# A change to a kernel

A Trainium2 kernel in Tile for eight cores. Each change is traced through the code before it is run; then its result is given, and at the end why.

## The inputs

From the reference program:

~~~python
D_MODEL = 1024
BATCH = 1
SEQ = 512
DEPTH = 1
GRID_W = 64
CTX_LEN = 256
F32 = jnp.float32
NORM_EPS = 1e-6
HG_HEADS = 4
HG_HEAD_DIM = 128
HG_WIDTH = HG_HEADS * HG_HEAD_DIM
HG_CHUNK = 32
HG_EXP_CLIP = 30.0
AT_HEADS = 8
AT_KV_HEADS = 2
AT_HEAD_DIM = 64
AT_GROUP = AT_HEADS // AT_KV_HEADS
AT_Q_BLOCK = 128
ROPE_THETA = 10000.0
HY_WIDTH = 512
HY_EMB_DIM = 33
HY_BANDS = (HY_EMB_DIM - 1) // 2
HY_FILTER_WIDTH = 64
HY_INNER = 2
HY_FAST_DECAY = 0.3
HY_SLOW_DECAY = 1.5
HY_TARGET = 1e-2
D_FF = 2816
SPLIT_SIZES = (HG_WIDTH, HG_WIDTH, HG_WIDTH, HG_WIDTH, HG_WIDTH,
               AT_HEADS * AT_HEAD_DIM, AT_KV_HEADS * AT_HEAD_DIM, AT_KV_HEADS * AT_HEAD_DIM,
               3 * HY_WIDTH, 3 * D_MODEL)
D_IN = sum(SPLIT_SIZES)
SPLIT_POINTS = tuple(sum(SPLIT_SIZES[:i + 1]) for i in range(len(SPLIT_SIZES) - 1))
kernel_name = "hybrid_dit_hgrn2_gqa_hyena_ctxprefix"
~~~

The reference program's inputs, by name, type and shape, before any split over the cores:

~~~text
x: bfloat16 [1, 512, 1024]
c: bfloat16 [1, 1024]
ctx: bfloat16 [1, 256, 1024]
c_ctx: bfloat16 [1024]
w_ada: bfloat16 [1, 1024, 6144]
b_ada: bfloat16 [1, 6144]
g_pre_mix: bfloat16 [1, 1024]
g_post_mix: bfloat16 [1, 1024]
g_pre_ffn: bfloat16 [1, 1024]
g_post_ffn: bfloat16 [1, 1024]
w_in: bfloat16 [1, 1024, 7936]
hg_lower_bounds: bfloat16 [1, 2, 512]
hg_norm: bfloat16 [1, 128]
q_norm: bfloat16 [1, 64]
k_norm: bfloat16 [1, 64]
hy_conv_w: bfloat16 [1, 3, 1536]
hy_conv_b: bfloat16 [1, 1536]
hy_w1: bfloat16 [1, 33, 64]
hy_b1: bfloat16 [1, 64]
hy_wi: bfloat16 [1, 2, 64, 64]
hy_bi: bfloat16 [1, 2, 64]
hy_freq: bfloat16 [1, 64]
hy_w_last: bfloat16 [1, 64, 1024]
hy_bias: bfloat16 [1, 512]
w_oa: bfloat16 [1, 512, 1024]
w_ob: bfloat16 [1, 512, 1024]
w_oc: bfloat16 [1, 512, 1024]
w_out: bfloat16 [1, 1024, 1024]
w_up: bfloat16 [1, 1024, 5632]
ffn_conv_w: bfloat16 [1, 3, 5632]
ffn_conv_b: bfloat16 [1, 5632]
w_down: bfloat16 [1, 2816, 1024]
~~~

## The kernel

This version passes the check below. Parts that the changes do not touch are left out, as marked.

~~~python
import math
import ml_dtypes
import numpy as np
import concourse.bass as bass
from concourse import mybir
F32 = mybir.dt.float32
BF = mybir.dt.bfloat16
U8 = mybir.dt.uint8
AF = mybir.ActivationFunctionType
OP = mybir.AluOpType
GROUPS = [list(range(8))]
EPS = 1e-6
L = 512
ds = bass.ds
def input_shard_spec():
    c8 = ("core_a", "core_b", "hbm")
    return {
        "w_oa": (None, None, c8),
        "w_ob": (None, None, c8),
        "w_oc": (None, None, c8),
        "w_down": (None, c8, None),
    }
def _tables():
# ... lines 24 to 41 left out
    dft = np.stack([np.cos(ang), np.sin(ang)], axis=1)
# ... lines 43 to 45 left out
    col = np.tile(np.arange(64), rows).astype(np.float32)
# ... lines 47 to 89 left out
def kernel(tc, ins, outs, dbg=None):
    nc = tc.nc
    T = {k: nc.inline_tensor(v, name="tab_" + k) for k, v in _tables().items()}
# ... lines 93 to 101 left out
    ):
        def S(name, shape, dt=BF):
            return sb.tile(list(shape), dt, name=name)
        def temps(tag, bufs):
            return lambda name, shape, dt=BF: wk.tile(list(shape), dt, name=name, tag=tag, bufs=bufs)
        VH, VT, VY = temps("th", 4), temps("ta", 5), temps("ty", 4)
        def banks(tag, bufs):
            return lambda shape, dt=F32: psp.tile(list(shape), dt, name=tag, tag=tag, bufs=bufs)
        PA, PS, PC = banks("pa", 2), banks("ps", 2), banks("pc", 2)
        PB = lambda shape, dt=F32: PS([128, 1024], F32)
        def gather(dst, src_, stream, whole=None):
            with tc.collective(
                replica_groups=GROUPS, shared_outs=[dst if whole is None else whole], sems=1, stream=stream
            ) as cc:
                n = cc.remote_dma_broadcast_einops(dst, src_, remote_sem=cc.sems[0], repeat="R p f -> S p R f")
                cc.wait_inc(cc.sems[0], n, acquire=[dst if whole is None else whole])
        def dump(name, ap):
            if dbg is not None:
                dbg(nc, name, ap)
        ident = S("ident", [128, 128])
        VA = S("VA", [16, 128])
        VB = S("VB", [10, 128])
        VB2 = S("VB2", [28, 128])
        vh = S("vh", [128, 28], F32)
        VC = S("VC", [4, 64])
        VC2 = S("VC2", [17, 64])
        VD = S("VD", [8, 384])
# ... lines 129 to 135 left out
        wxv = S("wxv", [128, 8, 128])
# ... lines 137 to 143 left out
        cf = S("cf", [128, 12 + 128], F32)
        wl = S("wl", [64, 2, 64])
        decay = S("decay", [128, 4, 64], F32)
        cb = S("cb", [128, 512 + 1024])
        dft = S("dft", [128, 4, 2, L])
# ... lines 149 to 161 left out
        def load(out_, in_, lag=2):
            d = sp.dma_start(out=out_, in_=in_)
            if len(big) >= lag:
                tc.add_manual_dep(
                    d.ins,
                    big[-lag].ins.name,
                    mybir.DependencyInfo(mybir.DependencyClass.Sync, mybir.DependencyReason.DATA),
                    reason="few loads in flight",
                )
            big.append(d)
# ... lines 172 to 187 left out
        def win(out_, col, n):
            load(out_, w_in[:, :, ds(col, n)])
# ... lines 190 to 222 left out
        win(wxv[:, :, 0:64], pid * 64 + 3840, 64)
        win(wxv[:, :, 64:128], pid * 64 + 4352, 64)
        for g in range(3):
            win(wg[:, :, g, :], pid * 128 + 4864 + 1024 * g, 128)
# ... lines 227 to 250 left out
        dve.memset(epst[:], EPS)
        PSc = S("PSc", [128, 4, 257], F32)
        pe_ = PSc[:].rearrange("p (a b) c -> p a b c", b=2)
        dve.memset(pe_[:, :, 0, 256:257], 1.0)
        dve.memset(pe_[:, :, 1, 0:1], 1.0)
        zero1 = S("zero1", [128, 1], F32)
        dve.memset(zero1[:], 0.0)
        perm = cb[:, 0:512].rearrange("p (a b) -> p a b", a=4)
        sel = cb[:, 512:1536].rearrange("p (j g b) -> p j g b", j=2, g=4)
        quarter = S("quarter", [128, 4, 128])
        pool.memset(quarter[:], 0.0)
        for g in range(4):
            pool.memset(quarter[:, g, 32 * g : 32 * g + 32], 1.0)
        gate = [None]
        inphase = []
        def order(inst, after):
            tc.add_manual_dep(
                inst.ins,
                after.ins.name,
                mybir.DependencyInfo(mybir.DependencyClass.NoSync, mybir.DependencyReason.DATA),
                reason="table",
            )
        def phase(setname):
            g = act.preload_act_table_set(setname)
            for i_ in inphase:
                order(g, i_)
            inphase.clear()
            inphase.append(g)
            gate[0] = g
        def ACT(*a, **k):
            r = act.activation(*a, **k)
            if gate[0] is not None:
                order(r, gate[0])
            inphase.append(r)
            return r
        def sigmoids(f, k, z):
            n_ = z.shape[-1]
            t_ = wk.tile([128, 2, 256], F32, name="tnh", tag="ty", bufs=4)
            tv_ = t_[:] if len(z.shape) == 3 else t_[:, 0, :]
            ACT(tv_, z, AF.Tanh, scale=0.5)
            dve.tensor_scalar(f, tv_, 0.5, 0.5, OP.mult, OP.add)
            act.activation(k, tv_, AF.Identity, bias=half[:], scale=-0.5)
        def rstd_from(out_ap, in_ap, n):
            ACT(out_ap, in_ap, AF.Ln, bias=epst[0 : out_ap.shape[0], :], scale=1.0 / n)
            ACT(out_ap, out_ap, AF.Exp, scale=-0.5)
        gate[0] = g0
        inphase.append(g0)
        with tc.high_priority():
# ... lines 299 to 313 left out
            for g in range(2):
# ... lines 315 to 320 left out
                else:
                    act.copy(xt[:, g], b[:])
            def xgather(g):
                gather(xa[:, g].rearrange("p r k t -> p r (k t)"), xt[:, g].rearrange("p k t -> p (k t)"), "x%d" % g, xa[:, g])
            xgather(0)
        with tc.high_priority():
            bk = PA([128, 16], BF)
            pe.transpose(bk[:], VA[:], ident[0:16, 0:16])
            src = S("src", [128, 8, 2])
            ACT(src[:].rearrange("p k s -> p s k"), bk[:].rearrange("p (s k) -> p s k", s=2), AF.Silu)
            bk = PA([128, 10], BF)
            pe.transpose(bk[:], VB[:, :], ident[0:10, 0:10])
            vb = S("vb", [128, 10], F32)
            dve.tensor_copy(vb[:], bk[:])
            b = PA([128, 4])
            for j in range(2):
                for k in range(8):
# ... lines 338 to 341 left out
            modi = dve.tensor_tensor(
                mod[:],
                b[:].rearrange("p (j s) -> p j s", s=2),
                vb[:, 8:10].unsqueeze(2).to_broadcast([128, 2, 2]),
                OP.add,
            )
            mall = S("mall", [128, 16, 2], F32)
            gather(mall[:].rearrange("p (r j) s -> p r (j s)", r=8), mod[:].rearrange("p j s -> p (j s)"), "ada", mall[:])
        modp = S("modp", [128, 4], F32)
        pi = pool.tensor_copy(modp[:], mod[:].rearrange("p j s -> p (j s)"))
        with tc.high_priority(), tc.issue_after(pi.ins):
            xgather(1)
        gs1 = S("gs1", [128, 8, 2], F32)
        with tc.high_priority():
            dve.scalar_tensor_tensor(
                gs1[:], mall[:, 8:16, :], 1.0, vb[:, 0:8].unsqueeze(2).to_broadcast([128, 8, 2]), OP.add, OP.mult
            )
            hx = S("hx", [128, 8, 768])
            for k in range(8):
                xk = xa[:, k // 4, :, k % 4, :]
                lastd = dve.tensor_scalar(
                    hx[:, k, 0:512].rearrange("p (r t) -> p r t", r=8),
                    xk[:, :, 0:64],
                    gs1[:, k, 0:1],
                    mall[:, k, 0:1],
                    OP.mult,
                    OP.add,
                )
                xc_ = hx[:, k, 512:768].rearrange("p (r t) -> p r t", r=8)
                if k % 2:
                    act.activation(xc_, xk[:, :, 64:96], AF.Identity, bias=mall[:, k, 1:2], scale=gs1[:, k, 1:2])
                else:
                    pool.tensor_scalar(xc_, xk[:, :, 64:96], gs1[:, k, 1:2], mall[:, k, 1:2], OP.mult, OP.add)
        dump("hx", hx[:])
        def proj(out_ap, lhs, rhs):
            for k in range(8):
                pe.matmul(out_ap, lhs(k), rhs(k), start=k == 0, stop=k == 7)
        own = lambda k: hx[:, k, ds(th * 256, 256)]
        oth = lambda k: hx[:, k, ds(256 - th * 256, 256)]
        ctxr = lambda k: hx[:, k, 512:768]
        allx = lambda k: hx[:, k, 0:512]
        bk = PC([128, 4], BF)
        order(pe.transpose(bk[0:64, 0:4], VC[:, :], ident[0:4, 0:4]), lastm)
        vc = S("vc", [64, 4], F32)
        order(dve.tensor_copy(vc[:], bk[0:64, 0:4]), modi)
        frs = S("frs", [64, 1], F32)
        dve.tensor_scalar(frs[:], vc[:, 3:4], 1.0 / (2 * math.pi), None, OP.mult)
        order(dve.tensor_copy(hw1[:], hw1b[:]), modi)
        order(dve.tensor_copy(hwi[:], hwib[:]), modi)
        MAGIC = 12582912.0
        hall = S("hall", [64, 8, 64])
        curs = [zT[:]]
        def fstep(j):
            cur = curs[0]
            b = PC([64, 64])
            pe.matmul(b[:], hw1[:] if j == 0 else hwi[:, j - 1, :], cur, start=True, stop=True)
            y = wk.tile([64, 64], F32, name="fy", tag="fy", bufs=2)
            yi = dve.tensor_scalar(y[:], b[:], vc[:, j : j + 1], frs[:], OP.add, OP.mult)
            kf = wk.tile([64, 64], F32, name="fk", tag="fk", bufs=1)
            dve.tensor_scalar(kf[:], y[:], MAGIC, MAGIC, OP.add, OP.subtract)
            dve.tensor_tensor(y[:], y[:], kf[:], OP.subtract)
            h_ = S("fh%d" % j, [64, 64], F32 if j < 2 else BF)
            ACT(h_[:], y[:], AF.Sin, scale=2 * math.pi * (1 - 1e-6))
            curs[0] = h_[:]
            if j == 2:
                gather(hall[:], curs[0], "filt")
        for j in range(3):
            fstep(j)
# ... lines 410 to 412 left out
        def alt(tile_ap, m, lo, hi, slot_stride=256):
            base = tile_ap[:, 0, lo:hi]
            return bass.AP(
                base.tensor, base.offset, [list(base.ap[0]), [2 * m, (hi - lo) // (2 * m)], [slot_stride + m, 2], [1, m]]
            )
        b = PA([128, 2, 256])
        for g in range(2):
            proj(b[:, g, :], lambda k: w5[:, k, 1 + g, :], own)
        sigmoids(Tf[:], Kt[:], b[:])
        b = PC([128, 2, 256])
        for g in range(2):
            proj(b[:, g, :], lambda k: w5[:, k, 1 + g, :], ctxr)
        fc = VH("fc", [128, 2, 256], F32)
        kc = VH("kc", [128, 2, 256], F32)
        sigmoids(fc[:], kc[:], b[:])
        bq = PA([128, 256])
        proj(bq[:], lambda k: w5[:, k, 0, :], own)
        q0 = S("q0", [128, 256])
        dve.tensor_copy(q0[:], bq[:])
        dve.tensor_tensor(Qt[:, 0, :], bq[:], Tf[:, 1, :], OP.mult)
        dve.tensor_tensor(Qt[:, 1, :], bq[:], Tf[:, 0, :], OP.mult)
        K0 = S("K0", [128, 256])
        dve.tensor_tensor(K0[:], Kt[:, 0, :], Kt[:, 1, :], OP.add)
        AT = S("AT", [128, 6, 256])
        atdiag = bass.AP(AT[:].tensor, AT[:].offset, [list(AT[:].ap[0]), [384, 2], [1, 128]])
        b = PA([128, 2, 128])
        for c in range(2):
            pe.matmul(b[:, c, :], K0[:, c * 128 : c * 128 + 128], q0[:, c * 128 : c * 128 + 128], start=True, stop=True)
        dve.tensor_copy(atdiag, b[:])
        Tms = [Tf]
        def level(l):
            Tm = Tms[0]
            m = 1 << l
            nb = 256 // m
            if l < 7:
                b = PA([128, 2, 128])
                for c in range(2):
                    for e in range(2):
                        pe.matmul(
                            b[:, c, :].rearrange("p (a e m) -> p a e m", e=2, m=m)[:, :, e, :],
                            Kt[:, 1 - e, c * 128 : c * 128 + 128],
                            Qt[:, e, c * 128 : c * 128 + 128].rearrange("p (a e m) -> p a e m", e=2, m=m)[:, :, e, :],
                            start=True,
                            stop=True,
                        )
            else:
                b = PA([128, 2, 128])
                pe.matmul(b[:, 0, :], Kt[:, 0, 0:128], Qt[:, 1, 128:256], start=True, stop=True)
                pe.matmul(b[:, 1, :], Kt[:, 1, 128:256], Qt[:, 0, 0:128], start=True, stop=True)
            kv = alt(Kt[:], m, 0, 256)
            qv = alt(Qt[:], m, 0, 256)
            t0 = Tm[:, 0, 0:1]
            pstep = list(t0.ap[0])
            kt_in = bass.AP(t0.tensor, t0.offset + 1, [pstep, [2, nb // 2], [nb - 1, 2], [0, m]])
            qt_in = bass.AP(t0.tensor, t0.offset + nb + 1, [pstep, [2, nb // 2], [-nb - 1, 2], [0, m]])
            dve.tensor_tensor(qv, qv, qt_in, OP.mult)
            if l < 7:
                pool.tensor_tensor(kv, kv, kt_in, OP.mult)
                dve.copy_predicated(
                    atdiag, mask[:, l, :].unsqueeze(1).to_broadcast([128, 2, 128]), b[:]
                )
                Tn = S("T%d" % (l + 1), [128, 2, nb // 2], F32)
                tv = Tm[:].rearrange("p s (a e) -> p s a e", e=2)
                dve.tensor_tensor(Tn[:], tv[:, :, :, 0], tv[:, :, :, 1], OP.mult)
                Tms[0] = Tn
            else:
                act.copy(AT[:, 0, 128:256], b[:, 0, :])
                act.copy(AT[:, 1, 0:128], b[:, 1, :])
        level(0)
        b = PC([128, 256])
        proj(b[:], lambda k: w5[:, k, ds(2 - th, 1), :].rearrange("p a c -> p (a c)"), oth)
        fo = VH("fo", [128, 256], F32)
        ko = VH("ko", [128, 256], F32)
# ... lines 486 to 504 left out
        t1 = PS([128, 2, 512])
# ... lines 506 to 515 left out
        v2 = S("v2", [128, 15], F32)
        wx0 = S("wx0", [128, 5], F32)
        act.copy(v2[:], bk[:, 0:15])
        act.copy(wx0[:], bt[:])
        hyd, qn, kn = (v2[:, i : i + 1] for i in (12, 13, 14))
        kn8 = S("kn8", [128, 1], F32)
        act.mul(kn8[:], kn, 0.125)
        proj(bkx, lambda k: wkx[:, k, :], allx)
        level(1)
        proj(bqa, lambda k: w5[:, k, 4, :], own)
        proj(bkc, lambda k: wkx[:, k, 0:64], ctxr)
        level(2)
        bz = PC([128, 256])
        proj(bz[:], lambda k: w5[:, k, 3, :], own)
        zs = S("zs", [128, 256], F32)
        ACT(zs[:], bz[:], AF.Silu)
# ... lines 532 to 535 left out
        act.mul(kz[:, 0:512], bkx[0:64, :], kn8[0:64, :])
        z0 = S("z0", [128, 514])
        h2_ = slice(64, 128)
        dve.memset(z0[h2_, 0:514:513], 0.0)
        dve.tensor_copy(z0[h2_, 1:513], bkx[h2_, :])
        sqq = VT("sqq", [128, 256])
        sqk = VT("sqk", [64, 768])
        act.activation(sqq[:], bqa, AF.Square)
        act.activation(sqk[:, 0:512], bkx[0:64, :], AF.Square)
        act.mul(kz[:, 512:768], bkc, kn8[0:64, :])
        act.activation(sqk[:, 512:768], bkc, AF.Square)
        qzr = VT("qzr", [128, 2, 256])
        for s in range(2):
            dve.tensor_tensor(qzr[:, s, :], qz[:], ropeq[:, s, :], OP.mult)
        kzr = VT("kzr", [64, 2, 512])
        for s in range(2):
            dve.tensor_tensor(kzr[:, s, :], kz[:, 0:512], ropek[:, s, :], OP.mult)
        level(3)
        vall = S("vall", [128, 6, 192])
        def vt(i2):
            b = PC([128, 2, 192])
            for i in range(2):
                t0 = (i2 * 2 + i) * 128
                for k in range(8):
                    pe.matmul(b[:, i, :], hx[:, k, t0 : t0 + 128], wv[:, k, :], start=k == 0, stop=k == 7)
            act.copy(vall[:, 2 * i2 : 2 * i2 + 2, :], b[:])
        vt(0)
        level(4)
        bsq = t2[:, 1, 0:256]
        pe.matmul(bsq, bones[:], sqq[:], start=True, stop=True)
        t3 = PS([128, 1024])
        pe.matmul(t3[:, 0:512], ones[0:64, :], sqk[:, 0:512], start=True, stop=True)
        pe.matmul(t3[:, 512:768], ones[0:64, :], sqk[:, 512:768], start=True, stop=True)
        rq = VT("rq", [128, 256], F32)
        rk = S("rk", [128, 768], F32)
        rstd_from(rq[:], bsq, 64)
        rstd_from(rk[:], t3[:, 0:768], 64)
        vt(1)
        level(5)
        t4 = PS([128, 2, 512])
        for s in range(2):
            pe.matmul(t4[:, 0, 0:256], perm[:, s, :], qzr[:, s, :], start=s == 0, stop=s == 1)
        qrT = S("qrT", [128, 256])
        dve.tensor_tensor(qrT[:], t4[:, 0, 0:256], rq[:], OP.mult)
        krT = S("krT", [128, 768])
        t5 = PS([128, 1024])
        for s in range(2):
            pe.matmul(t5[:, 0:512], perm[0:64, 2 + s, :], kzr[:, s, :], start=s == 0, stop=s == 1)
        pe.matmul(t5[:, 512:768], perm[0:64, 2, :], kz[:, 512:768], start=True, stop=True)
        dve.tensor_tensor(krT[:], t5[:, 0:768], rk[:], OP.mult)
        vt(2)
        vtok = vall[:, :, 0:128]
        zb = zero1[:].to_broadcast([128, 256])
        def scan_suffix(slot, f):
            dve.tensor_tensor_scan(PSc[:, slot, 0:256][:, ::-1], f[:, ::-1], zb, 1.0, OP.mult, OP.add)
        def scan_prefix(slot, f):
            dve.tensor_tensor_scan(PSc[:, slot, 1:257], f, zb, 1.0, OP.mult, OP.add)
        scan_suffix(0, fc[:, 0, :])
        scan_prefix(1, fc[:, 1, :])
        scan_suffix(2, fo[:])
        scan_prefix(3, fo[:])
        Kc = S("Kc", [128, 2, 256])
        Ko = S("Ko", [128, 2, 256])
        pool.tensor_tensor(Kc[:, 0, :], kc[:, 0, :], PSc[:, 0, 1:257], OP.mult)
        pool.tensor_tensor(Kc[:, 1, :], kc[:, 1, :], PSc[:, 1, 0:256], OP.mult)
        pool.tensor_tensor(Ko[:, 0, :], ko[:], PSc[:, 2, 1:257], OP.mult)
        pool.tensor_tensor(Ko[:, 1, :], ko[:], PSc[:, 3, 0:256], OP.mult)
        cq = S("cq", [128, 2], F32)
        dve.scalar_tensor_tensor(
            cq[:], tht[:, ::-1], PSc[:, 2, 0:1], tht[:], OP.mult, OP.add
        )
        level(6)
        b = PC([128, 4, 128])
        for i in range(4):
            pe.matmul(b[:, i, :], hall[:, 2 * i : 2 * i + 2, :].rearrange("a r t -> a (r t)"), wl[:].rearrange("a g c -> a (g c)"), start=True, stop=True)
        hf = VY("hf", [128, 4, 2, 64], F32)
        for g in range(2):
            dve.tensor_tensor(hf[:, :, g, :], b[:, :, g * 64 : g * 64 + 64], decay[:], OP.mult)
        hsd = S("hsd", [128, 4, 2, 64])
        dve.tensor_tensor(hsd[:, :, 0, :], hf[:, :, 0, :], hf[:, :, 1, :], OP.add)
        dve.tensor_tensor(hsd[:, :, 1, :], hf[:, :, 0, :], hf[:, :, 1, :], OP.subtract)
        kr_ = S("kfr", [128, 4, 64], F32)
        ki_ = S("kfi", [128, 2, 4, 64], F32)
        level(7)
        mneg = S("mneg", [128, 4], F32)
        psm = S("psm", [128, 4], F32)
        PT = S("PT", [128, 4, 6, 128])
        pbf = [VT("pbf", [128, 768]) for t in range(4)]
        bm = S("bm", [128, 256])
        stiles = {}
        def score(t):
            i, j = t // 2, t % 2
            hp = slice(64 * j, 64 * j + 64)
            st = PS([128, 1024])
            lhs = qrT[hp, i * 128 : i * 128 + 128]
            pe.matmul(st[:, 0:512], lhs, krT[hp, 0:512], start=True, stop=True)
            pe.matmul(st[:, 512:768], lhs, krT[hp, 512:768], start=True, stop=True)
            stiles[t] = st
        def soft(t):
            st = stiles[t]
            dve.reduce_max(mneg[:, t : t + 1], st[:, 0:768], axis=mybir.AxisListType.X, negate=True)
            ACT(pbf[t][:], st[:, 0:768], AF.Exp, bias=mneg[:, t : t + 1], accum_out=psm[:, t : t + 1])
            dve.reciprocal(psm[:, t : t + 1], psm[:, t : t + 1])
        def ptr(t):
            i, j = t // 2, t % 2
            b = PA([128, 6, 128], BF)
            for c in range(6):
                pe.transpose(b[:, c, :], pbf[t][:, c * 128 : c * 128 + 128], ident[:])
            if t % 2:
                act.copy(PT[:, t], b[:])
            else:
                dve.tensor_copy(PT[:, t], b[:])
        pvs = {}
        def pv(t):
            b = PA([128, 64])
            for c in range(6):
                pe.matmul(b[:], PT[:, t, c, :], vall[:, c, 128:192], start=c == 0, stop=c == 5)
            ob = wk.tile([128, 64], BF, name="ob", tag="ob", bufs=4)
            dve.tensor_scalar(ob[:], b[:], psm[:, t : t + 1], None, OP.mult)
            pvs[t] = ob
        gz = S("gz", [128, 3, 512])
        gt = gz
        def gate_z(g):
            b = PC([128, 512])
            proj(b[:], lambda k: wg[:, k, g, :], allx)
            act.copy(gz[:, g, :], b[:])
        dgx = S("dgx", [128, 3, 128])
        dg0 = S("dg0", [128, 3, 64])
        for t_ in range(3):
            dve.tensor_scalar(dgx[:, t_, :], ident[:], wx0[:, t_ : t_ + 1], None, OP.mult)
            dve.tensor_scalar(dg0[h2_, t_, :], ident[h2_, 64:128], v2[h2_, 3 * t_ : 3 * t_ + 1], None, OP.mult)
        zx = S("zx", [128, 514])
        dve.memset(zx[:, 0:514:513], 0.0)
        score(0)
        score(1)
        Qc = S("Qc", [128, 2, 256])
        for s in range(2):
            dve.tensor_scalar(Qc[:, s, :], Qt[:, s, :], cq[:, s : s + 1], None, OP.mult)
        b = PA([128, 2, 256])
        for c in range(2):
            pe.matmul(
                b[:, c, :],
                Ko[:, ds(1 - th, 1), c * 128 : c * 128 + 128].rearrange("p a c -> p (a c)"),
                Qt[:, ds(th, 1), :].rearrange("p a c -> p (a c)"),
                start=True,
                stop=True,
            )
        act.copy(AT[:, 2:4, :], b[:])
        b = PA([128, 2, 256])
        for c in range(2):
            pe.matmul(b[:, c, :], Kc[:, 0, c * 128 : c * 128 + 128], Qc[:, 1, :], start=True, stop=False)
            pe.matmul(b[:, c, :], Kc[:, 1, c * 128 : c * 128 + 128], Qc[:, 0, :], start=False, stop=True)
        dve.tensor_copy(AT[:, 4:6, :], b[:])
        dump("AT", AT[:])
        bxv = PC([128, 512])
        proj(bxv[:], lambda k: wxv[:, k, :], allx)
        act.copy(zx[:, 1:513], bxv[:])
        soft(0)
        def kd(ft):
            b = PC([128, 2, 128])
            for cs in range(2):
                for i in range(4):
                    pe.matmul(
                        b[:, cs, :],
                        dft[:, i, cs, ft * 128 : ft * 128 + 128],
                        hsd[:, i, :, :].rearrange("p g c -> p (g c)"),
                        start=i == 0,
                        stop=i == 3,
                    )
            t1 = wk.tile([128, 2, 64], F32, name="kt", tag="kt", bufs=2)
            act.activation(t1[:, 0, :], b[:, 1, 0:64], AF.Copy, scale=cf[:, 4 + ft : 5 + ft])
            act.activation(t1[:, 1, :], b[:, 1, 64:128], AF.Copy, scale=cf[:, 8 + ft : 9 + ft])
            dve.scalar_tensor_tensor(
                kr_[:, ft, :], b[:, 0, 0:64], cf[:, ft : ft + 1], t1[:, 0, :], OP.mult, OP.add
            )
            dve.scalar_tensor_tensor(
                ki_[:, 0, ft, :], b[:, 0, 64:128], cf[:, 4 + ft : 5 + ft], t1[:, 1, :], OP.mult, OP.add
            )
        bo = PA([128, 256])
        for n_, c in enumerate((0, 1, 2, 3, 4, 5)):
            if c < 2:
                lhs = vtok[:, ds(th * 2 + c, 1), :].rearrange("p a c -> p (a c)")
            elif c < 4:
                lhs = vtok[:, ds(2 - th * 2 + (c - 2), 1), :].rearrange("p a c -> p (a c)")
            else:
                lhs = vtok[:, c, :]
            pe.matmul(bo[:], lhs, AT[:, c, :], start=n_ == 0, stop=n_ == 5)
        sqo = VH("sqo", [128, 256])
        act.activation(sqo[:], bo[:], AF.Square)
        b = PA([128, 256])
        pe.matmul(b[:], ones[:], sqo[:], start=True, stop=True)
        rso = VH("rso", [128, 256], F32)
        rstd_from(rso[:], b[:], 128)
        og = VH("og", [128, 256], F32)
        dve.scalar_tensor_tensor(og[:], bo[:], wx0[:, 4:5], zs[:], OP.mult, OP.mult)
        am = S("am", [128, 256])
        dve.tensor_tensor(am[:], og[:], rso[:], OP.mult)
        dump("am", am[:])
        c_all = S("c_all", [128, 8, 256])
        a_all = ada1
        b_all = S("b_all", [128, 8, 256])
        gather(a_all[:], am[:], "a")
        kd(0)
        soft(1)
        b = PC([128, 512])
        for t_ in range(3):
            pe.matmul(b[:], dgx[:, t_, :], zx[:, t_ : t_ + 512], start=t_ == 0, stop=t_ == 2)
        cvx = VY("cvx", [64, 512], F32)
        act.activation(cvx[:], b[0:64, :], AF.Identity, bias=wx0[0:64, 3:4])
        u = S("u", [64, 512])
        dve.scalar_tensor_tensor(u[:], b[64:128, :], wx0[64:128, 3:4], cvx[:], OP.add, OP.mult)
        ptr(0)
        pv(0)
        score(2)
        kd(1)
        b = PC([128, 4, 64], BF)
        for i in range(4):
            pe.transpose(b[:, i, :], u[:, i * 128 : i * 128 + 128], ident[0:64, 0:64])
        uT = S("uT", [128, 4, 64])
        act.copy(uT[:], b[:])
        ptr(1)
        pv(1)
        score(3)
        soft(2)
        b = PC([64, 512])
        for t_ in range(3):
            pe.matmul(b[:], dg0[h2_, t_, :], z0[h2_, t_ : t_ + 512], start=t_ == 0, stop=t_ == 2)
        cv0 = S("cv0", [64, 512], F32)
        act.activation(cv0[:], b[:], AF.Identity, bias=v2[0:64, 9:10])
        kd(2)
        kd(3)
        dve.tensor_scalar(ki_[:, 1], ki_[:, 0], -1.0, None, OP.mult)
        bU = PC([128, 2, 4, 64])
        for ft in range(4):
            for cs in range(2):
                for i in range(4):
                    pe.matmul(
                        bU[:, cs, ft, :],
                        dft[:, i, cs, ft * 128 : ft * 128 + 128],
                        uT[:, i, :],
                        start=i == 0,
                        stop=i == 3,
                    )
        y1 = VY("y1", [128, 2, 4, 64], F32)
        y2 = VY("y2", [128, 2, 4, 64], F32)
        dve.tensor_tensor(y1[:], bU[:], kr_[:].unsqueeze(1).to_broadcast([128, 2, 4, 64]), OP.mult)
        dve.tensor_tensor(y2[:, 0], bU[:, 1], ki_[:, 0], OP.mult)
        dve.tensor_tensor(y2[:, 1], bU[:, 0], ki_[:, 1], OP.mult)
        Y = S("Y", [128, 2, 4, 64])
        dve.tensor_tensor(Y[:], y1[:], y2[:], OP.add)
        soft(3)
        ptr(2)
        pv(2)
        gate_z(0)
        ptr(3)
        pv(3)
        b = PA([128, 256], BF)
        for t in range(4):
            j, i = t % 2, t // 2
            pe.transpose(b[64 * j : 64 * j + 64, i * 128 : i * 128 + 128], pvs[t][:], ident[:])
        act.copy(bm[:], b[:])
        dump("bm", bm[:])
        gather(b_all[:], bm[:], "b")
        by = PC([64, 512])
        for cs in range(2):
            for ft in range(4):
                pe.matmul(by[:], Y[:, cs, ft, :], dft[:, ft, cs, :], start=cs == 0 and ft == 0, stop=cs == 1 and ft == 3)
        ct = VY("ct", [128, 256], F32)
        cm = S("cm", [128, 256])
        for h in range(2):
            hp, ht = slice(64 * h, 64 * h + 64), slice(256 * h, 256 * h + 256)
            dve.scalar_tensor_tensor(ct[hp, :], u[:, ht], hyd[0:64, :], by[:, ht], OP.mult, OP.add)
            dve.tensor_tensor(cm[hp, :], ct[hp, :], cv0[:, ht], OP.mult)
        dump("cm", cm[:])
        gather(c_all[:], cm[:], "c")
        gate_z(1)
        gate_z(2)
        bk = PC([128, 28], BF)
        pe.transpose(bk[:], VB2[:], ident[0:28, 0:28])
        dve.tensor_copy(vh[:], bk[:])
        b = PC([128, 4])
        for j in range(4):
            for k in range(8):
                pe.matmul(
                    b[:, j : j + 1], ada2[:, k, j * 128 : j * 128 + 128], src[:, k, 0:1], start=k == 0, stop=k == 7
                )
        mod2 = S("mod2", [128, 4], F32)
        dve.tensor_tensor(mod2[:], b[:], vh[:, 0:4], OP.add)
        mall2 = S("mall2", [128, 32], F32)
        gather(mall2[:].rearrange("p (r j) -> p r j", r=8), mod2[:], "ada2", mall2[:])
        b = PC([128, 24], BF)
        for i, n_ in enumerate((128, 128, 96)):
            pe.transpose(b[0:n_, i * 8 : i * 8 + 8], VD[:, i * 128 : i * 128 + n_], ident[0:8, 0:8])
        vd = S("vd", [128, 24], F32)
        dve.tensor_copy(vd[:, 0:16], b[:, 0:16])
        dve.tensor_copy(vd[0:96, 16:24], b[0:96, 16:24])
        vdr = vd[:].rearrange("p (i r a) -> p i r a", i=3, r=4)
        b = PC([128, 8, 64], BF)
        for k in range(8):
            pe.transpose(b[:, k, :], xc[:, k * 128 : k * 128 + 128], ident[0:64, 0:64])
        xT = S("xT", [128, 8, 64])
        act.copy(xT[:], b[:])
        gm8 = S("gm8", [128, 8], F32)
        gs8 = S("gs8", [128, 8], F32)
        g5 = S("g5", [128, 8], F32)
        dve.tensor_tensor(gm8[:], mall2[:, 0:8], vh[:, 4:12], OP.mult)
        dve.scalar_tensor_tensor(gs8[:], mall2[:, 16:24], 1.0, vh[:, 12:20], OP.add, OP.mult)
        dve.tensor_tensor(g5[:], mall2[:, 24:32], vh[:, 20:28], OP.mult)
        sh8 = mall2[:, 8:16]
        wvf = wv[:].rearrange("p k c -> p (k c)").rearrange("p (z k t) -> p z k t", z=3, k=8)
        GS, SH, x1 = wvf[:, 0], wvf[:, 1], wvf[:, 2]
        pool.tensor_copy(GS, gs8[:].unsqueeze(2).to_broadcast([128, 8, 64]))
        pool.tensor_copy(SH, sh8.unsqueeze(2).to_broadcast([128, 8, 64]))
        b = PC([128, 256])
        for j in range(2):
            for g in range(4):
                dg = wk.tile([128, 128], BF, name="dg", tag="dg", bufs=2)
                dve.tensor_scalar(dg[:], ident[:], g5[:, 2 * g + j : 2 * g + j + 1], None, OP.mult)
                pe.matmul(b[:, j * 128 : j * 128 + 128], quarter[:, g, :], dg[:], start=g == 0, stop=g == 3)
        G5 = S("G5", [128, 256], F32)
        act.copy(G5[:], b[:])
        phase("sigmoid_and_others")
        for g in range(3):
            ACT(gt[:, g, :], gz[:, g, :], AF.Sigmoid)
        phase("natural_log_exp_and_others")
        ba = PA([128, 512])
        for k in range(4):
            pe.matmul(ba[:], woa[:, k, :], a_all[:, 2 * k : 2 * k + 2, :].rearrange("p a t -> p (a t)"), start=k == 0, stop=k == 3)
        bb = PA([128, 512])
        for k in range(4):
            pe.matmul(bb[:], wob[:, k, :], b_all[:, 2 * k : 2 * k + 2, :].rearrange("p a t -> p (a t)"), start=k == 0, stop=k == 3)
        bct = PS([128, 2, 512])
        bc = [bct[:, h, 0:256] for h in range(2)]
        for k in range(8):
            for h in range(2):
                hp = slice(64 * h, 64 * h + 64)
                pe.matmul(bc[h], woc[hp, k, :], c_all[hp, k, :], start=k == 0, stop=k == 7)
        m1 = VY("m1", [128, 512])
        m2 = VY("m2", [128, 512])
        m3 = VY("m3", [128, 512])
        mT = S("mT", [128, 512])
        dve.tensor_tensor(m1[:], ba[:], gt[:, 0, :], OP.mult)
        dve.tensor_tensor(m2[:], bb[:], gt[:, 1, :], OP.mult)
        dve.tensor_tensor(m1[:], m1[:], m2[:], OP.add)
        for h in range(2):
            ht = slice(256 * h, 256 * h + 256)
            dve.tensor_tensor(m3[:, ht], bc[h], gt[:, 2, ht], OP.mult)
        dve.tensor_tensor(
            mT[:].rearrange("p (s h t) -> p h s t", s=8, h=2),
            m1[:].rearrange("p (h s t) -> p h s t", s=8, h=2),
            m3[:].rearrange("p (h s t) -> p h s t", s=8, h=2),
            OP.add,
        )
        dump("mT", mT[:])
        ma = S("ma", [128, 8, 64])
        with tc.collective(replica_groups=GROUPS, shared_outs=[ma[:]], sems=1, stream="m") as cc:
# ... lines 892 to 901 left out
        def over_ch(ap):
            return ap.unsqueeze(2).to_broadcast([128, 8, 64])
        def over_blk(ap):
            return ap.unsqueeze(1).to_broadcast([128, 8, 64])
        def tok_rstd(name, src_ap):
            sq = VH(name + "q", [128, 8, 64])
            act.activation(sq[:], src_ap, AF.Square)
            b = PC([128, 64])
            for blk in range(8):
                pe.matmul(b[:], ones[:], sq[:, blk, :], start=blk == 0, stop=blk == 7)
            r = S(name, [128, 64], F32)
            rb = S(name + "b", [128, 64])
            ACT(r[:], b[:], AF.Ln, bias=epst[:], scale=1.0 / 1024)
            ACT(rb[:], r[:], AF.Exp, scale=-0.5)
            return rb
# ... lines 917 to 957 left out
        NI = (128, 128, 96)
# ... lines 959 to 1062 left out
~~~

## The check

Each version is built for the chip and then run in the instruction-level simulator with its race detector on. The run must end, and the outputs must be finite and agree with the reference within bounds. A version can fail by a data race, a semaphore race, a deadlock, NaN or inf, wrong values, a read of memory that it has not written, or a refusal by the build. The simulator fills memory that was never written with NaN and refuses most reads of bytes that still belong to an earlier tile. Tile gives a tile its slot at its first write; tiles of one tag take their slots in the order in which the code first writes them, while other ready work may be reordered; a deadlock over slots is found when the kernel is built. The race detector takes semaphore waits and drains, with what follows from them, as order. Queue order serves between TensorE's matmuls and transposes, except in the row-tile case below; on another engine it does not order a compute instruction's write after an earlier compute instruction's read, whatever the distance. It also counts as data races, when nothing orders them, two engines on one PSUM bank and 32-partition quadrant, reads included; two matmuls from different row tiles of one tiling mode into one bank and quadrant; and two Pool instructions in which different Q7 cores both read or both write the same 16 partitions, the cores being counted from each operand's start partition. A wait on an engine's compute instruction covers its earlier compute instructions. Most reads of SBUF or PSUM bytes last written under another tensor's name are refused, padding included.

## Change 1, to the kernel above

~~~diff
--- before.py
+++ after.py
@@ -257,10 +257,6 @@
         dve.memset(zero1[:], 0.0)
         perm = cb[:, 0:512].rearrange("p (a b) -> p a b", a=4)
         sel = cb[:, 512:1536].rearrange("p (j g b) -> p j g b", j=2, g=4)
-        quarter = S("quarter", [128, 4, 128])
-        pool.memset(quarter[:], 0.0)
-        for g in range(4):
-            pool.memset(quarter[:, g, 32 * g : 32 * g + 32], 1.0)
         gate = [None]
         inphase = []
         def order(inst, after):
@@ -353,11 +349,13 @@
             xgather(1)
         gs1 = S("gs1", [128, 8, 2], F32)
         with tc.high_priority():
-            dve.scalar_tensor_tensor(
+            gsi = dve.scalar_tensor_tensor(
                 gs1[:], mall[:, 8:16, :], 1.0, vb[:, 0:8].unsqueeze(2).to_broadcast([128, 8, 2]), OP.add, OP.mult
             )
             hx = S("hx", [128, 8, 768])
             for k in range(8):
+                if k == 4:
+                    mid = lastd
                 xk = xa[:, k // 4, :, k % 4, :]
                 lastd = dve.tensor_scalar(
                     hx[:, k, 0:512].rearrange("p (r t) -> p r t", r=8),
@@ -397,6 +395,8 @@
             pe.matmul(b[:], hw1[:] if j == 0 else hwi[:, j - 1, :], cur, start=True, stop=True)
             y = wk.tile([64, 64], F32, name="fy", tag="fy", bufs=2)
             yi = dve.tensor_scalar(y[:], b[:], vc[:, j : j + 1], frs[:], OP.add, OP.mult)
+            if j > 0:
+                order(yi, (gsi, mid)[j - 1])
             kf = wk.tile([64, 64], F32, name="fk", tag="fk", bufs=1)
             dve.tensor_scalar(kf[:], y[:], MAGIC, MAGIC, OP.add, OP.subtract)
             dve.tensor_tensor(y[:], y[:], kf[:], OP.subtract)
@@ -440,6 +440,7 @@
             pe.matmul(b[:, c, :], K0[:, c * 128 : c * 128 + 128], q0[:, c * 128 : c * 128 + 128], start=True, stop=True)
         dve.tensor_copy(atdiag, b[:])
         Tms = [Tf]
+        lvq = [None]
         def level(l):
             Tm = Tms[0]
             m = 1 << l
@@ -465,7 +466,7 @@
             pstep = list(t0.ap[0])
             kt_in = bass.AP(t0.tensor, t0.offset + 1, [pstep, [2, nb // 2], [nb - 1, 2], [0, m]])
             qt_in = bass.AP(t0.tensor, t0.offset + nb + 1, [pstep, [2, nb // 2], [-nb - 1, 2], [0, m]])
-            dve.tensor_tensor(qv, qv, qt_in, OP.mult)
+            lvq[0] = dve.tensor_tensor(qv, qv, qt_in, OP.mult)
             if l < 7:
                 pool.tensor_tensor(kv, kv, kt_in, OP.mult)
                 dve.copy_predicated(
@@ -583,11 +584,23 @@
             pe.matmul(t5[:, 0:512], perm[0:64, 2 + s, :], kzr[:, s, :], start=s == 0, stop=s == 1)
         pe.matmul(t5[:, 512:768], perm[0:64, 2, :], kz[:, 512:768], start=True, stop=True)
         dve.tensor_tensor(krT[:], t5[:, 0:768], rk[:], OP.mult)
+        b = PC([128, 4, 128])
+        for i in range(4):
+            pe.matmul(b[:, i, :], hall[:, 2 * i : 2 * i + 2, :].rearrange("a r t -> a (r t)"), wl[:].rearrange("a g c -> a (g c)"), start=True, stop=True)
+        hf = VY("hf", [128, 4, 2, 64], F32)
+        for g in range(2):
+            dve.tensor_tensor(hf[:, :, g, :], b[:, :, g * 64 : g * 64 + 64], decay[:], OP.mult)
+        hsd = S("hsd", [128, 4, 2, 64])
+        dve.tensor_tensor(hsd[:, :, 0, :], hf[:, :, 0, :], hf[:, :, 1, :], OP.add)
+        dve.tensor_tensor(hsd[:, :, 1, :], hf[:, :, 0, :], hf[:, :, 1, :], OP.subtract)
+        kr_ = S("kfr", [128, 4, 64], F32)
+        ki_ = S("kfi", [128, 2, 4, 64], F32)
         vt(2)
         vtok = vall[:, :, 0:128]
+        level(6)
         zb = zero1[:].to_broadcast([128, 256])
         def scan_suffix(slot, f):
-            dve.tensor_tensor_scan(PSc[:, slot, 0:256][:, ::-1], f[:, ::-1], zb, 1.0, OP.mult, OP.add)
+            order(dve.tensor_tensor_scan(PSc[:, slot, 0:256][:, ::-1], f[:, ::-1], zb, 1.0, OP.mult, OP.add), lvq[0])
         def scan_prefix(slot, f):
             dve.tensor_tensor_scan(PSc[:, slot, 1:257], f, zb, 1.0, OP.mult, OP.add)
         scan_suffix(0, fc[:, 0, :])
@@ -604,18 +617,26 @@
         dve.scalar_tensor_tensor(
             cq[:], tht[:, ::-1], PSc[:, 2, 0:1], tht[:], OP.mult, OP.add
         )
-        level(6)
-        b = PC([128, 4, 128])
-        for i in range(4):
-            pe.matmul(b[:, i, :], hall[:, 2 * i : 2 * i + 2, :].rearrange("a r t -> a (r t)"), wl[:].rearrange("a g c -> a (g c)"), start=True, stop=True)
-        hf = VY("hf", [128, 4, 2, 64], F32)
-        for g in range(2):
-            dve.tensor_tensor(hf[:, :, g, :], b[:, :, g * 64 : g * 64 + 64], decay[:], OP.mult)
-        hsd = S("hsd", [128, 4, 2, 64])
-        dve.tensor_tensor(hsd[:, :, 0, :], hf[:, :, 0, :], hf[:, :, 1, :], OP.add)
-        dve.tensor_tensor(hsd[:, :, 1, :], hf[:, :, 0, :], hf[:, :, 1, :], OP.subtract)
-        kr_ = S("kfr", [128, 4, 64], F32)
-        ki_ = S("kfi", [128, 2, 4, 64], F32)
+        def kd(ft):
+            b = PC([128, 2, 128])
+            for cs in range(2):
+                for i in range(4):
+                    pe.matmul(
+                        b[:, cs, :],
+                        dft[:, i, cs, ft * 128 : ft * 128 + 128],
+                        hsd[:, i, :, :].rearrange("p g c -> p (g c)"),
+                        start=i == 0,
+                        stop=i == 3,
+                    )
+            t1 = wk.tile([128, 2, 64], F32, name="kt", tag="kt", bufs=2)
+            act.activation(t1[:, 0, :], b[:, 1, 0:64], AF.Copy, scale=cf[:, 4 + ft : 5 + ft])
+            act.activation(t1[:, 1, :], b[:, 1, 64:128], AF.Copy, scale=cf[:, 8 + ft : 9 + ft])
+            dve.scalar_tensor_tensor(
+                kr_[:, ft, :], b[:, 0, 0:64], cf[:, ft : ft + 1], t1[:, 0, :], OP.mult, OP.add
+            )
+            dve.scalar_tensor_tensor(
+                ki_[:, 0, ft, :], b[:, 0, 64:128], cf[:, 4 + ft : 5 + ft], t1[:, 1, :], OP.mult, OP.add
+            )
         level(7)
         mneg = S("mneg", [128, 4], F32)
         psm = S("psm", [128, 4], F32)
@@ -668,6 +689,9 @@
         dve.memset(zx[:, 0:514:513], 0.0)
         score(0)
         score(1)
+        bxv = PC([128, 512])
+        proj(bxv[:], lambda k: wxv[:, k, :], allx)
+        act.copy(zx[:, 1:513], bxv[:])
         Qc = S("Qc", [128, 2, 256])
         for s in range(2):
             dve.tensor_scalar(Qc[:, s, :], Qt[:, s, :], cq[:, s : s + 1], None, OP.mult)
@@ -687,30 +711,24 @@
             pe.matmul(b[:, c, :], Kc[:, 1, c * 128 : c * 128 + 128], Qc[:, 0, :], start=False, stop=True)
         dve.tensor_copy(AT[:, 4:6, :], b[:])
         dump("AT", AT[:])
-        bxv = PC([128, 512])
-        proj(bxv[:], lambda k: wxv[:, k, :], allx)
-        act.copy(zx[:, 1:513], bxv[:])
         soft(0)
-        def kd(ft):
-            b = PC([128, 2, 128])
-            for cs in range(2):
-                for i in range(4):
-                    pe.matmul(
-                        b[:, cs, :],
-                        dft[:, i, cs, ft * 128 : ft * 128 + 128],
-                        hsd[:, i, :, :].rearrange("p g c -> p (g c)"),
-                        start=i == 0,
-                        stop=i == 3,
-                    )
-            t1 = wk.tile([128, 2, 64], F32, name="kt", tag="kt", bufs=2)
-            act.activation(t1[:, 0, :], b[:, 1, 0:64], AF.Copy, scale=cf[:, 4 + ft : 5 + ft])
-            act.activation(t1[:, 1, :], b[:, 1, 64:128], AF.Copy, scale=cf[:, 8 + ft : 9 + ft])
-            dve.scalar_tensor_tensor(
-                kr_[:, ft, :], b[:, 0, 0:64], cf[:, ft : ft + 1], t1[:, 0, :], OP.mult, OP.add
-            )
-            dve.scalar_tensor_tensor(
-                ki_[:, 0, ft, :], b[:, 0, 64:128], cf[:, 4 + ft : 5 + ft], t1[:, 1, :], OP.mult, OP.add
-            )
+        b = PC([128, 512])
+        for t_ in range(3):
+            pe.matmul(b[:], dgx[:, t_, :], zx[:, t_ : t_ + 512], start=t_ == 0, stop=t_ == 2)
+        cvx = VY("cvx", [64, 512], F32)
+        act.activation(cvx[:], b[0:64, :], AF.Identity, bias=wx0[0:64, 3:4])
+        u = S("u", [64, 512])
+        dve.scalar_tensor_tensor(u[:], b[64:128, :], wx0[64:128, 3:4], cvx[:], OP.add, OP.mult)
+        soft(1)
+        kd(0)
+        ptr(0)
+        pv(0)
+        score(2)
+        b = PC([128, 4, 64], BF)
+        for i in range(4):
+            pe.transpose(b[:, i, :], u[:, i * 128 : i * 128 + 128], ident[0:64, 0:64])
+        uT = S("uT", [128, 4, 64])
+        act.copy(uT[:], b[:])
         bo = PA([128, 256])
         for n_, c in enumerate((0, 1, 2, 3, 4, 5)):
             if c < 2:
@@ -735,36 +753,17 @@
         a_all = ada1
         b_all = S("b_all", [128, 8, 256])
         gather(a_all[:], am[:], "a")
-        kd(0)
-        soft(1)
-        b = PC([128, 512])
-        for t_ in range(3):
-            pe.matmul(b[:], dgx[:, t_, :], zx[:, t_ : t_ + 512], start=t_ == 0, stop=t_ == 2)
-        cvx = VY("cvx", [64, 512], F32)
-        act.activation(cvx[:], b[0:64, :], AF.Identity, bias=wx0[0:64, 3:4])
-        u = S("u", [64, 512])
-        dve.scalar_tensor_tensor(u[:], b[64:128, :], wx0[64:128, 3:4], cvx[:], OP.add, OP.mult)
-        ptr(0)
-        pv(0)
-        score(2)
         kd(1)
-        b = PC([128, 4, 64], BF)
-        for i in range(4):
-            pe.transpose(b[:, i, :], u[:, i * 128 : i * 128 + 128], ident[0:64, 0:64])
-        uT = S("uT", [128, 4, 64])
-        act.copy(uT[:], b[:])
         ptr(1)
         pv(1)
         score(3)
         soft(2)
+        kd(2)
         b = PC([64, 512])
         for t_ in range(3):
             pe.matmul(b[:], dg0[h2_, t_, :], z0[h2_, t_ : t_ + 512], start=t_ == 0, stop=t_ == 2)
         cv0 = S("cv0", [64, 512], F32)
         act.activation(cv0[:], b[:], AF.Identity, bias=v2[0:64, 9:10])
-        kd(2)
-        kd(3)
-        dve.tensor_scalar(ki_[:, 1], ki_[:, 0], -1.0, None, OP.mult)
         bU = PC([128, 2, 4, 64])
         for ft in range(4):
             for cs in range(2):
@@ -784,9 +783,10 @@
         Y = S("Y", [128, 2, 4, 64])
         dve.tensor_tensor(Y[:], y1[:], y2[:], OP.add)
         soft(3)
+        kd(3)
+        dve.tensor_scalar(ki_[:, 1], ki_[:, 0], -1.0, None, OP.mult)
         ptr(2)
         pv(2)
-        gate_z(0)
         ptr(3)
         pv(3)
         b = PA([128, 256], BF)
@@ -808,8 +808,8 @@
             dve.tensor_tensor(cm[hp, :], ct[hp, :], cv0[:, ht], OP.mult)
         dump("cm", cm[:])
         gather(c_all[:], cm[:], "c")
+        gate_z(0)
         gate_z(1)
-        gate_z(2)
         bk = PC([128, 28], BF)
         pe.transpose(bk[:], VB2[:], ident[0:28, 0:28])
         dve.tensor_copy(vh[:], bk[:])
@@ -848,12 +848,15 @@
         pool.tensor_copy(SH, sh8.unsqueeze(2).to_broadcast([128, 8, 64]))
         b = PC([128, 256])
         for j in range(2):
-            for g in range(4):
-                dg = wk.tile([128, 128], BF, name="dg", tag="dg", bufs=2)
-                dve.tensor_scalar(dg[:], ident[:], g5[:, 2 * g + j : 2 * g + j + 1], None, OP.mult)
-                pe.matmul(b[:, j * 128 : j * 128 + 128], quarter[:, g, :], dg[:], start=g == 0, stop=g == 3)
+            dg = wk.tile([128, 4, 32], BF, name="dg", tag="dg", bufs=2)
+            g5j = g5[:].rearrange("p (g j) -> p g j", j=2)[:, :, j]
+            dve.tensor_copy(dg[:], g5j.unsqueeze(2).to_broadcast([128, 4, 32]))
+            pe.matmul(
+                b[:, j * 128 : j * 128 + 128], dg[:].rearrange("p g t -> p (g t)"), ident[:], start=True, stop=True
+            )
         G5 = S("G5", [128, 256], F32)
         act.copy(G5[:], b[:])
+        gate_z(2)
         phase("sigmoid_and_others")
         for g in range(3):
             ACT(gt[:, g, :], gz[:, g, :], AF.Sigmoid)
~~~

### Trace

1. The hunks, in order.
 - `quarter` and its five Pool memsets are removed.
 - `gsi` and `mid` are kept as instruction handles. `fstep` orders `yi` after `gsi` (j=1) and `mid` (j=2).
 - `lvq[0]` holds the Qt multiply of the latest level.
 - The `hall` matmuls, `hf`, `hsd`, `kr_`, `ki_` move up before `vt(2)` (tags pc, ty). `level(6)` moves before the scans. `scan_suffix` gets an order on `lvq[0]`.
 - The definition of `kd` moves up. `bxv` moves before `Qc`.
 - The `cvx`/`u`, `soft(1)`, `kd(0)`, `ptr(0)`, `pv(0)`, `score(2)`, `uT` group moves before `bo`.
 - `kd(2)` moves before the `dg0` convolution. `kd(3)` and the negation into `ki_[:, 1]` move after `soft(3)`.
 - `gate_z(0)` moves after the gather of c, and `gate_z(2)` after `G5`.
 - `dg` becomes [128, 4, 32] with one matmul per j.

2. `quarter`: the printed uses are its memsets and the G5 matmul, both changed. Uses inside left-out lines cannot be seen. Does the new matmul give the same G5? Old: out[m, n] = sum over p of quarter[p, g, m] * g5[p, 2g+j] * I[p, n], which is g5[n, 2g+j] for m in 32g..32g+31. New: `dg[:]` as [128, 128] has column m = 32g+t holding g5[p, 2g+j]; times `ident` it gives out[m, n] = g5[n, 2g+j]. For m=0, j=0 this is g5[n, 0]; for m=70, g=2, j=1 it is g5[n, 5]; for m=127, j=1 it is g5[n, 7]. These agree. The source is SBUF F32 on the Vector engine with a step of 2 and then a step of 0; the destination is bf16 SBUF. Both matmul operands are bf16, as before.

3. The `mid` handle: at k=4 `lastd` is the instruction from k=3, so it is defined. Can the orders form a loop? `gsi` reads `mall` and `vb`; the k=3 scale reads `xa`, `gs1` and `mall`. Neither reads a filter product. `fstep` 1 and 2 come later in the code, and both ends are Vector instructions, so a NoSync edge on that engine only sets the issue order. No cycle.

4. `level(6)` before the scans: it reads `Tms[0]` = T6, made by `level(5)`, with m=64, nb=4, and touches Kt, Qt and atdiag. The scans read `fc` and `fo` and write PSc. There is no shared data. `lvq[0]` is the level 6 multiply when `scan_suffix` runs, an earlier Vector instruction that waits for nothing from a scan. `level(7)` still follows, with T7 written by `level(6)`, and `Qc` still reads Qt after `level(7)`.

5. The filter block moved up: `hall` is received in the gather issued from `fstep(2)`, which is earlier; `wl` and `decay` are loaded in left-out lines, with the declarations above. `b` is [128, 4, 128] F32 = 2048 bytes, one bank. Tag ty has four slots: three `tnh` users (the last presumably in the left-out fo/ko lines), then `hf`, which is read by the `hsd` operations next to it and then free. `cvx`, `y1`, `y2`, `ct` follow as before. `y1` is held until `Y` reads it together with the later ty tile `y2`, and the four slots have room for both.

6. PSUM slots in the regrouped part. Tag ps: `score(0)` and `score(1)` hold both; `score(2)` now comes after `soft(0)` and `soft(1)`, so the st0 slot has its readers ahead of it. `score(3)` needs st1, released after `soft(1)`. Tag pa: `ptr(0)`, `pv(0)`, `bo`, the `ones` sum. `bo` is last read by `og`, before `ptr(1)`. Only two are live at once. Tag pc: `bxv`, the `dgx` result, the `kd(0)` bank, the transposes of `u`, each drained next to its writer. No slot cycle shows.

7. Data of that group: `zx[:, 1:513]` is written from `bxv` before the `dgx` matmuls; the two edge columns have the memset. `u` is read by its transposes after its write. `ptr(0)` reads `pbf[0]` from `soft(0)`. `bo` reads AT slots 0 to 5, all written before `soft(0)`. Closed.

8. The `kd` family. Who fills `kr_` and `ki_` before `y1` and `y2`? Calls in the new order: `kd(0)` after `soft(1)`, `kd(1)` after the gather of a, `kd(2)` after `soft(2)`. Each writes `kr_[:, ft, :]` and `ki_[:, 0, ft, :]`. At that point `kr_` has ft 0, 1, 2; that is 192 of 256 elements per partition. `ki_[:, 0]` likewise has 192 of 256. `ki_[:, 1]` has nothing.

9. Next in the code come the `bU` matmuls (ft 0..3, both cs), and then the unchanged lines:
 `dve.tensor_tensor(y1[:], bU[:], kr_[:].unsqueeze(1).to_broadcast([128, 2, 4, 64]), OP.mult)`,
 `dve.tensor_tensor(y2[:, 0], bU[:, 1], ki_[:, 0], OP.mult)`,
 `dve.tensor_tensor(y2[:, 1], bU[:, 0], ki_[:, 1], OP.mult)`.
 The first reads ft=3 of `kr_`, the second ft=3 of `ki_[:, 0]`, the third all 256 elements of `ki_[:, 1]`. `Y` is formed, `soft(3)` follows, and only then do `kd(3)` and `dve.tensor_scalar(ki_[:, 1], ki_[:, 0], -1.0, ...)` run.

10. Could scheduling bring `kd(3)` forward? Dependencies follow the traced order, so the write of `kr_[:, 3, :]` is a write after the read by `y1` and is held behind it. The negation is likewise behind `y2[:, 1]`. No manual edge reverses that. Is there another writer? `S("kfr", ...)` and `S("kfi", ...)` carry their own names, and no memset of either is printed; the only printed writers are in `kd` and the negation. So the reads take bytes never written under those names.

11. Remaining places: `gate_z(0)`, `gate_z(1)` and `gate_z(2)` all write `gz` before the Sigmoid calls. `gate_z(2)` takes a pc bank after `G5` has its copy issued. `wg` is not overlaid in the printed lines. These close.

12. Weighing: the reordered levels, the filter block, the slots and the new G5 matmul hold. One fault is certain on every schedule: `y1`, `y2[:, 0]` and `y2[:, 1]` read the ft=3 part and the whole negated half before `kd(3)` and the negation write them. If such a read were let through, the NaN fill would reach `Y`, `by` and `cm`, but the cause and first event is the unwritten read. The forecast is a read of memory never written.

Verdict before the run: it reads memory that it has not written, or goes out of bounds (chance of passing: 2 in 100).

### Result

The version read memory that it had not written, or went out of bounds.

~~~text
concourse.bass_interp.WorkerFailure: Worker process crashed during simulation: 1 (exit code 1), 5 (exit code 1), 6 (exit code 1), 7 (exit code 1), 8 (exit code 1)
Worker 1 raised RuntimeError: Attempt to read data for sbuf tensor kfr_645 (id: 111) accessed memory that's partially uninitialized
(The other workers' errors are in this exception's `raised`, and on stderr.)
~~~

## Trying a fix

Steps 8 to 10 found it: `kfr_645` is the tile `kr_`, named "kfr", and its "partially uninitialized" part is the ft=3 quarter read by `y1`. A repair must write it, and `ki_[:, 1]`, before the products; the place before `bU` does both.

~~~diff
--- before.py
+++ after.py
@@ -765,4 +765,6 @@
         cv0 = S("cv0", [64, 512], F32)
         act.activation(cv0[:], b[:], AF.Identity, bias=v2[0:64, 9:10])
+        kd(3)
+        dve.tensor_scalar(ki_[:, 1], ki_[:, 0], -1.0, None, OP.mult)
         bU = PC([128, 2, 4, 64])
         for ft in range(4):
@@ -784,6 +786,4 @@
         dve.tensor_tensor(Y[:], y1[:], y2[:], OP.add)
         soft(3)
-        kd(3)
-        dve.tensor_scalar(ki_[:, 1], ki_[:, 0], -1.0, None, OP.mult)
         ptr(2)
         pv(2)
~~~

All four `kd` calls and the negation now precede `y1` and `y2`, so both tiles are fully written. Tag pc goes through `kd(2)`, the `dg0` result, `kd(3)` and `bU`, each earlier bank drained by readers that wait on nothing later. No tile or space is added. What remains is a second fault hidden behind the first, such as an overlay of `hx` or `wg` in left-out lines that the later `gate_z` calls would meet; this seems unlikely. Chance of passing: 90 in 100.

The patched version passed the check.

The pass confirms the cause and cures the fault: the products read four written frequency blocks and a whole negated half. It also shows the other hunks hold together in this order, though none was tested alone; the patched version was not run on a chip. It gives up the place of `kd(3)` after `soft(3)`. Between the `bU` matmuls and `y1` would also do by the code. The forecast's doubt about `hx` and `wg` guessed at left-out lines.

## Why change 1 failed

Dependencies follow the traced order, so a later write of a slice is held behind an earlier read that covers that slice, and the check refuses most reads of unwritten bytes, these among them. Before the change, `kd(2)`, `kd(3)` and the negation stood ahead of the `bU` matmuls, and that protected the products. A chip would be harmed (not run): `Y` would be built in part from whatever SBUF held, and the values of the late `kd(3)` would reach nothing.

The trace in hindsight. Steps 8 to 10 decided it, and they hold. Step 5 rested partly on left-out lines for the third `tnh` user, and step 2 for hidden uses of `quarter`. The first run reached simulation, so the build found no slot deadlock, as steps 5 and 6 expected. It left open the races and values after the failing read; the pass of the patched version settles them for that version. The trace named no second fault, and none showed.

To carry over. When calls that each fill one slice of a tile are spread out among other work, list for each read the slices that it covers and check that each is written ahead of it, and include anything derived from them, such as the negated half here.
